# A change to a kernel

A Trainium2 kernel in raw Bass. Each change is traced through the code before it is run; then its result is given, and at the end why.

## The inputs

From the reference program:

~~~python
D_MODEL = 1024
BATCH = 1
SEQ = 256
DEPTH = 2
GRID_W = 64
CTX_LEN = 256
N_MIXERS = 3
N_MOD = 9
NORM_EPS = 1e-6
D_FF = 2816
FFT_GROUPS = 8
FFT_GROUP_W = D_MODEL // FFT_GROUPS
RET_HEADS = D_MODEL // 256
RET_DK = D_MODEL // RET_HEADS
RET_DV = 2 * RET_DK
RET_HK = RET_HEADS * RET_DK
RET_HV = RET_HEADS * RET_DV
RET_CHUNK = 128
ROPE_BASE = 10000.0
ROPE_FREQS = RET_DK // 4
S5_GROUP = 16
S5_GROUPS = D_MODEL // S5_GROUP
S5_STATE = 64
S5_DT_MIN = 0.001
S5_DT_MAX = 0.1
S5_C_STD = 0.5
N_FNET = (DEPTH + 2) // N_MIXERS
N_RET = (DEPTH + 1) // N_MIXERS
N_S5 = DEPTH // N_MIXERS
D_MIX = D_MODEL
SSD_INNER = D_MIX // 2
SSD_HEAD_DIM = 64
SSD_HEADS = SSD_INNER // SSD_HEAD_DIM
SSD_GROUPS = 2
SSD_STATE = 128
SSD_CONV = 4
SSD_CHUNK = 128
SSD_XBC = SSD_INNER + 2 * SSD_GROUPS * SSD_STATE
POOL_WIDTH = D_MIX // 4
POOL_GROUPS = 4
POOL_GROUP_DIM = POOL_WIDTH // POOL_GROUPS
ATTN_WIDTH = D_MIX - SSD_INNER - POOL_WIDTH
ATTN_HEAD_DIM = 64
ROPE_THETA = 500000.0
def setup_inputs(seed=0):
    out = dict(first_inputs(seed))
    for name, value in second_inputs(seed + 1).items():
        if name != "x":
            out[name + "_2"] = value
    return out
def setup_inputs(seed=0):
    import zlib
    import numpy as np
    out = dict(_drawn_inputs(seed))
    spreads = {}
    factors = {'norm_g': 3.113, 'conv_b_2': 4.713, 'd_skip_2': 2.803}
    for name, (base, spread) in spreads.items():
        noise = np.random.default_rng([zlib.crc32(name.encode()), seed]).standard_normal(out[name].shape)
        drawn = base * np.exp(spread * noise) if base else spread * noise
        out[name] = jnp.asarray(drawn.astype(out[name].dtype))
    for name, factor in factors.items():
        out[name] = (out[name] * factor).astype(out[name].dtype)
    return out
~~~

## The kernel

This version passes the check below. Parts that the changes do not touch are left out, as marked.

~~~python
import math
import numpy as np
import concourse.bass as bass
from concourse import mybir
from contextlib import ExitStack
P = 128
D = 1024
DT = D // P
SEQ = 256
NTOK = 2 * SEQ
DFF = 2816
FT = DFF // P
# ... lines 13 to 34 left out
class Gemm:
    def __init__(self, name, n, ks, src, tokens, mode="feature", act="u", evac=None, k_outer=False, riders=0,
                 rider_src=None, first=0, **more):
        self.name, self.n, self.ks, self.src, self.tokens = name, n, ks, src, tokens
        self.mode, self.act, self.evac, self.k_outer = mode, act, evac, k_outer
        self.riders, self.rider_src, self.first = riders, rider_src, first
# ... lines 41 to 46 stand in the diff
        if self.k_outer and isinstance(it, int) and it == 0:
            return [("main", p, s, k) for s, k in zip(starts, self.ks) for p in range(2)] + ride
        main = [("main", p, s, k) for p in range(2) for s, k in zip(starts, self.ks)]
        if not main or not ride:
            return main + ride
        assert len(main) == len(ride)
        return [unit for both in zip(main, ride) for unit in both]
    def closes(self, it, kind, pair):
        return 1 + max(u for u, (what, p, _, _) in enumerate(self.order(it)) if (what, p) == (kind, pair))
    def counts(self):
        out = {"unit": self.n * self.units, "unit_div": self.n * self.units // RING,
               "rider": self.n * self.riders}
        if self.ks:
            out["pair"] = self.n
        if self.evac == "swiglu":
# ... lines 62 to 67 stand in the diff
        self.kind, self.c, self.more, self.name = kind, counts, more, kind
    def counts(self):
        return self.c
class Tally:
    def __init__(self):
        self.n = {}
    def __getitem__(self, k):
        return self.n.get(k, 0)
# ... lines 76 to 78 left out
    def enter(self, layer, stages):
        self.start, self.per = dict(self.n), {}
        for s in stages:
            for k, v in s.counts().items():
                self.per[k] = self.per.get(k, 0) + v
        for k, v in self.per.items():
            self.n[k] = layer * v + self.start.get(k, 0)
# ... lines 86 to 89 left out
def loop(eng, a, b, body):
    if b - a == 1:
        body(a)
    elif b > a:
# ... lines 94 to 142 left out
def build(nc, T):
# ... lines 144 to 153 left out
    def stats(tokens, source, half=False, of="h"):
        c = {"stat": 1} if source == "gemm" else {"stat": 1, "sq": 4, "sum": 2}
        return Stage("stats", c, tokens=tokens, source=source, half=half)
    def rider_cols(i, piece, tile=0):
        return in_turn(T["w_mod"][i], piece * 3 * D + tile * P)
# ... lines 159 to 166 stand in the diff
                tokens = NTOK if i == 0 or piece < 2 else SEQ
                if (i, piece) != (0, 0):
                    out.append(stats(tokens, "gemm"))
                out.append(Stage("apply", {"xr": DT, "uhi": DT, "ulo": DT}, tokens=tokens, mod=True, piece=piece))
                if piece != 1:
# ... lines 172 to 174 left out
                    parts = [(6, rider_cols(*ahead[0]), coef_stage(*ahead[0]), (ahead[0][1], 0))] if ahead else []
                    if (i, piece) == (0, 0):
                        parts = [(2, rider_cols(0, 0, 16), coef_stage(0, 0, (16, 24)), (0, 16))] + parts
                    parts.append((FT // 2 - sum(p[0] for p in parts), None, None, None))
                    for n, src, after, brings in parts:
                        out.append(Gemm("up", n, [4, 4], two_halves(w, DFF, at), tokens, evac="swiglu",
                                        k_outer=at == 0, waits="ulo" if at == 0 else None, wide=True, first=at,
                                        riders=2 if src else 0, rider_src=src, brings=brings))
# ... lines 183 to 185 left out
                    more = dict(riders=6, rider_src=rider_cols(*ahead[1]), brings=(ahead[1][1], 0)) if len(ahead) == 2 else {}
                    out.append(Gemm("down", 2, [4, 4, 4, 4, 3, 3], in_turn(T["ffn_w_out"][i, j]), tokens, act="g",
                                    evac="resid", waits="g", wide=True, piece=piece, **more))
                    if len(ahead) == 2:
                        out.append(coef_stage(*ahead[1]))
                elif i == 0:
                    out.append(Stage("fourier", {"fl": 16}, tokens=tokens))
                    out.append(Gemm("fnet", 2, [4, 4], in_turn(T["fnet_w_out"][0]), tokens, evac="resid",
                                    waits="fl", piece=1))
                else:
                    w = T["ret_w_in"][0]
                    out.append(Gemm("q", 2, [4, 4], in_turn(w), SEQ, evac="to_q", k_outer=True, waits="ulo"))
                    out.append(Gemm("k", 2, [4, 4], in_turn(w, D), NTOK, evac="to_k"))
                    out.append(Gemm("v", 4, [4, 4], in_turn(w, 2 * D), NTOK, mode="tokens", evac="to_v"))
                    out.append(Gemm("gate", 4, [4, 4], in_turn(w, 4 * D), SEQ, evac="to_gate"))
                    out.append(Stage("retention", {"mix_lo": RET_HEADS}))
                    out.append(Gemm("ret_out", 2, [4, 4, 4, 4], in_turn(T["ret_w_out"][0]), SEQ, evac="resid",
                                    waits="mix_lo", view="ret", piece=1))
        out.append(stats(SEQ, "gemm"))
        out.append(Stage("final", {"post": DT}))
        return out
    def block2(l):
        w = lambda name: T[name][l]
        wi = w("w_in_2")
        fixed = lambda cols: (lambda it, pair, k0, kt: rows(wi)[:, k0:k0 + kt, cols[pair]:cols[pair] + UCOLS])
# ... lines 211 to 218 stand in the diff
                    stats(SEQ, "gemm", half=True, of="f"), Stage("post", {"post": DT, "px": DT}, gain=post)]
        return ffn(1, "pre1", "post1") + [
            stats(SEQ, "post"), Stage("apply", {"xr": DT, "uhi": DT, "ulo": DT}, tokens=SEQ, gain="mix_pre"),
            Gemm("z", 1, [4, 4], in_turn(wi, 0), SEQ, evac="to_z", k_outer=True, waits="ulo"),
            Gemm("pool_v", 1, [4, 4], fixed((1544, 2312)), SEQ, mode="tokens", evac="to_pool_v"),
            Gemm("q_k", 1, [4, 4], fixed((1800, 2056)), SEQ, evac="to_q_k"),
            Gemm("xbc", 2, [4, 4], in_turn(wi, 512), SEQ, evac="to_xbc"),
            Stage("mixer", {"mix_lo": 3}),
            Gemm("mix_out", 2, [4, 4], in_turn(w("w_out_2")), SEQ, evac="store", waits="mix_lo"),
            stats(SEQ, "gemm", of="f"), Stage("post", {"post": DT, "px": DT}, gain="mix_post")
        ] + ffn(2, "pre2", "post2")
    def follower(stages, j):
        return next((s for s in stages[j + 1:] if isinstance(s, Gemm)), None)
    ctx = ExitStack()
    with ctx:
# ... lines 234 to 236 left out
        def sb(name, shape, dt=f32):
            return ctx.enter_context(nc.sbuf_tensor(name, shape, dt))
        def sem(name):
            return ctx.enter_context(nc.semaphore(name))
        h = sb("h", [P, DT, NTOK])
        f_out = h[:, :, SEQ:NTOK]
        u_hi, u_lo = sb("u_hi", [P, DT, NTOK], f32r), sb("u_lo", [P, DT, NTOK], f32r)
        raw = sb("raw", [P, RING, KT_MAX * UCOLS])
        w_hi = sb("w_hi", [P, RING, KT_MAX * UCOLS], f32r)
        w_lo = sb("w_lo", [P, RING, KT_MAX * UCOLS], f32r)
        ones = sb("ones", [P, P])
        acc = sb("acc", [P, 2, NTOK])
        rstd = sb("rstd", [P, NTOK])
        tmp1, tmp2 = sb("tmp1", [P, 2, NTOK]), sb("tmp2", [P, 2, NTOK])
        vec = sb("vec", [P, VEC_N])
        lvec = sb("lvec", [P, LAYER_N])
        mod = sb("mod", [P, 3, 24, 2])
# ... lines 254 to 259 stand in the diff
        g_hi, g_lo = overlay([("g_hi", [P, FT, NTOK], f32r), ("g_lo", [P, FT, NTOK], f32r)])
        dft, dft_hi, dft_lo, ab_hi, ab_lo = overlay([
            ("dft", [P, 5, SEQ], f32), ("dft_hi", [P, 5, SEQ], f32r), ("dft_lo", [P, 5, SEQ], f32r),
            ("ab_hi", [P, 2, NTOK], f32r), ("ab_lo", [P, 2, NTOK], f32r)])
        rq, rk, rv, rg, rtab, decay, weighted, lgam = overlay([
            ("rq", [P, DT, SEQ], f32), ("rk", [P, DT, NTOK], f32), ("rv", [P, 4, 2 * D], f32),
            ("rg", [P, 16, SEQ], f32), ("rtab", [P, 1664], f32), ("decay_w", [P, 4, SEQ], f32),
            ("weighted", [P, 4, SEQ], f32), ("lgam", [P, 64], f32)])
        ro = tmp1[:, :, :].rearrange("p a (b n) -> p (a b) n", n=SEQ)
        rt = tmp2[:, :, :].rearrange("p a (b n) -> p (a b) n", n=SEQ)
# ... lines 270 to 291 left out
        ps = ctx.enter_context(nc.psum_tensor("ps", [P, 8, 512], f32))
# ... lines 293 to 295 left out
        def lv(name, a=0, n=1):
            return lvec[:, LAYER_AT[name] + a:LAYER_AT[name] + a + n]
# ... lines 298 to 300 left out
        banks01_read = sem("banks01_read")
        banks23_read = sem("banks23_read")
        x_landed = sem("x_landed")
# ... lines 304 to 317 left out
        sums_ready = sem("sums_ready")
        stat_ready = sem("stat_ready")
        root_ready = sem("root_ready")
        rstd_ready = sem("rstd_ready")
        scaled_ready = sem("scaled_ready")
        u_hi_ready = sem("u_hi_ready")
# ... lines 324 to 329 stand in the diff
        post_ready = sem("post_ready")
        post_scaled_ready = sem("post_scaled_ready")
        dft_hi_ready = sem("dft_hi_ready")
        dft_lo_ready = sem("dft_lo_ready")
        ab_ready = sem("ab_ready")
# ... lines 335 to 402 left out
        def begun(value):
            return not isinstance(value, int) or value > 0
# ... lines 405 to 424 left out
        def sp_gemm(sp, g, t):
            def turn(it):
                for u, (kind, pair, k0, kt) in enumerate(g.order(it)):
# ... lines 428 to 431 left out
                    src = (g.src(it, pair, k0, kt) if kind == "main" else
                           g.rider_src(it * (g.riders // 2) + pair // 2, pair % 2, k0, kt))
                    sp.dma_start(dst, src).then_inc(raw_landed[slot], 16)
            turn(0)
            loop(sp, 1, g.n, turn)
        def split_hi(act, g, t, it, u):
# ... lines 438 to 443 left out
            act.activation(w_hi[:, slot, 0:cols], raw[:, slot, 0:cols], ACT.Copy).then_inc(hi_ready, 1)
        def split_lo(dve, g, t, it, u):
# ... lines 446 to 448 left out
            dve.tensor_tensor(w_lo[:, slot, 0:cols], raw[:, slot, 0:cols], w_hi[:, slot, 0:cols].bitcast(f32),
                              ALU.subtract).then_inc(lo_ready, 1)
        def stream(eng, g, t, nxt, split, evacuate, turn_rows=None):
            t_next = {"unit": t["unit"] + g.n * g.units, "unit_div": t["unit_div"] + g.n * (g.units // RING)}
            def turn(it):
                last = isinstance(it, int) and it == g.n - 1
                for u in range(g.units):
# ... lines 456 to 458 left out
                    elif not last:
                        split(eng, g, t, it + 1, v - g.units)
                    elif nxt is not None:
                        split(eng, nxt, t_next, 0, v - g.units)
                    kind, pair = g.order(it)[u][:2]
                    if g.closes(it, kind, pair) == u + 1:
                        if kind == "main":
                            evacuate(eng, g, t, it, pair)
                        elif turn_rows:
# ... lines 468 to 472 left out
        def dve_turn_rows(dve, g, t, it, r):
            if begun(it * g.units + t["unit"] + g.closes(it, "rider", r)):
                dve.wait_ge(unit_used, it * g.units + t["unit"] + g.closes(it, "rider", r))
            if begun(it * g.riders + r + t["rider"] - 1):
                dve.wait_ge(parts_added, it * g.riders + r + t["rider"] - 1)
# ... lines 478 to 481 left out
            ins.then_inc(rows_turned, 1)
            dve.wait_ge(rows_turned, it * g.riders + r + t["rider"] + 1)
            piece, j0 = g.more["brings"]
            four = turned[:, r % 2, :, 0:4].rearrange("p j (s x) -> p j s x", x=2)
            dve.tensor_tensor(mod[:, piece, bass.ds((it * g.riders + r) * 2 + j0, 2), :], four[:, :, :, 0],
                              four[:, :, :, 1], ALU.add).then_inc(parts_added, 1)
        def complete(eng, g, t, it, pair):
            if begun(it * g.units + t["unit"] + g.closes(it, "main", pair)):
                eng.wait_ge(unit_used, it * g.units + t["unit"] + g.closes(it, "main", pair))
        def blocks(g, pair):
            return ps[:, 2 * pair:2 * pair + 2, 0:g.tokens]
        def act_evacuate(act, g, t, it, pair):
            done = read[pair]
# ... lines 495 to 504 stand in the diff
                    act.activation(hi[:, bass.ds((it + g.first) * 2, 2), 0:g.tokens], tmp2[:, :, 0:g.tokens],
                                   ACT.Copy).then_inc(g_hi_ready, 1)
                return
            if g.squares:
                act.wait_ge(done, it + t["pair"] + 1)
                act_square(act, f_out if g.evac == "store" else h, g.tokens, 2 * it + pair, t)
                return
            complete(act, g, t, it, pair)
            func = ACT.Silu if g.evac in ("to_gate", "to_z") else ACT.Copy
            if g.evac == "to_v":
                src = ps[:, 2 * pair:2 * pair + 2, :].rearrange("p b (c n) -> p (b c) n", c=2)
                dst = rv[:, :, bass.ds(it * 2 * UCOLS + pair * UCOLS, UCOLS)]
            elif g.evac == "to_pool_v":
                src = ps[:, 2 * pair, :].rearrange("p (c n) -> p c n", c=2)
                dst = (pool_u, att_v)[pair][:, :, :]
            elif g.evac == "to_q_k":
                src, dst = blocks(g, pair), qk[:, 2 * pair:2 * pair + 2, :]
            elif g.evac == "to_xbc":
                src, dst = blocks(g, pair), xpad[:, tile2, 3:3 + SEQ]
            else:
                to = {"to_q": rq, "to_k": rk, "to_gate": rg, "to_z": zs}[g.evac]
                src, dst = blocks(g, pair), to[:, tile2, 0:g.tokens]
            act.activation(dst, src, func).then_inc(done, 1)
# ... lines 528 to 540 stand in the diff
                    dve.tensor_tensor(lo[:, two, 0:g.tokens], tmp2[:, :, 0:g.tokens],
                                      hi[:, two, 0:g.tokens].bitcast(f32), ALU.subtract
                                      ).then_inc(g_lo_ready, 1)
                return
            if g.squares and 2 * it + pair >= 2:
                dve_add_squares(dve, g.tokens, 2 * it + pair - 1, t)
            if g.evac == "store":
                complete(dve, g, t, it, pair)
                dve.tensor_copy(f_out[:, bass.ds(it * 4 + 2 * pair, 2), :], blocks(g, pair)).then_inc(done, 1)
            elif g.evac == "resid":
                complete(dve, g, t, it, pair)
                for b in range(2):
                    for s in range(g.tokens // SEQ):
                        tile, tok = it * 4 + 2 * pair + b, slice(s * SEQ, (s + 1) * SEQ)
                        ins = dve.scalar_tensor_tensor(h[:, tile, tok], ps[:, 2 * pair + b, tok],
                                                       mod[:, g.more["piece"], 16 + tile, s:s + 1], h[:, tile, tok],
                                                       ALU.mult, ALU.add)
                ins.then_inc(done, 1)
        def pe_gemm(pe, g, t):
            def turn(it):
                for u, (kind, pair, k0, kt) in enumerate(g.order(it)):
                    slot = u % RING
                    if kind == "main" and k0 == 0:
                        if begun(it + t["pair"]):
                            pe.wait_ge(read[pair], it + t["pair"])
                    if kind == "rider" and k0 == 0:
                        if it_is_first(it) and pair == 0 and begun(t["stat"]):
                            pe.wait_ge(root_ready, t["stat"])
                        if begun(it * g.riders + pair + t["rider"] - 1):
                            pe.wait_ge(rows_turned, it * g.riders + pair + t["rider"] - 1)
                    pe.wait_ge(lo_ready, it * g.units + u + t["unit"] + 1)
                    final = k0 + kt == sum(g.ks)
                    if kind == "rider":
                        for k in range(kt):
                            for w in (w_hi, w_lo):
                                ins = pe.matmul(ps[:, 4 + pair % 2, 0:UCOLS], cond_cols[:, 4 * (k0 + k):4 * (k0 + k) + P],
                                                w[:, slot, k * UCOLS:(k + 1) * UCOLS],
                                                start=k0 + k == 0 and w is w_hi,
                                                stop=k0 + k == DT - 1 and w is w_lo)
                    elif g.mode == "tokens":
                        for tb in range(g.tokens // P):
                            out = ps[:, 2 * pair + tb // 2, (tb % 2) * UCOLS:(tb % 2 + 1) * UCOLS]
                            for k in range(kt):
                                if tb == 0 and it_is_first(it):
# ... lines 585 to 591 left out
                    else:
                        for b in range(2):
                            out = ps[:, 2 * pair + b, 0:g.tokens]
                            for k in range(kt):
                                if b == 0 and it_is_first(it):
                                    arrived(pe, g, t, k0 + k)
                                hi, lo = operand(g, k0 + k)
                                cols = slice(k * UCOLS + b * P, k * UCOLS + b * P + P)
                                for n, (w, a) in enumerate(((w_hi, hi), (w_hi, lo), (w_lo, hi))):
# ... lines 601 to 606 stand in the diff
            return isinstance(it, int) and it == 0
        def arrived(pe, g, t, k):
            what = g.more.get("waits")
            if what == "ulo":
                if begun(t["ulo"] - DT + k + 1):
                    pe.wait_ge(u_lo_ready, t["ulo"] - DT + k + 1)
            elif what == "g" and k in (0, 19, 20):
                if begun(t["g"] - (FT // 2) + k // 2 + 1 if k else t["g"] - 2):
                    pe.wait_ge(g_lo_ready, t["g"] - (FT // 2) + k // 2 + 1 if k else t["g"] - 2)
            elif what == "fl" and k == 0:
                pe.wait_ge(f_lo_ready, 16)
            elif what == "mix_lo" and k == 0:
                if begun(t["mix_lo"]):
                    pe.wait_ge(mix_lo_ready, t["mix_lo"])
        def act_square(act, source, n, m, t):
            first_pair = isinstance(m, int) and m == 0
            if not first_pair and m >= 2:
                act.wait_ge(sums_ready, t["sum"] + m - 1)
            out = acc if first_pair else tmp1
            act.activation(out[:, :, 0:n], source[:, 2 * m:2 * m + 2, 0:n], ACT.Square
                           ).then_inc(squares_ready, 1)
        def dve_add_squares(dve, n, m, t):
            dve.wait_ge(squares_ready, t["sq"] + m + 1)
# ... lines 630 to 642 stand in the diff
            act.activation(rstd[:, 0:n], ps[:, STAT, 0:n], ACT.Sqrt, scale=four / D,
                           bias=eps[:, 1:2] if four == 4.0 else eps[:, 0:1]).then_inc(root_ready, 1)
        def dve_stats(dve, g, t):
            n = g.more["tokens"]
            if g.more["source"] != "gemm":
                for m in (1, 2):
                    dve_add_squares(dve, n, m, t)
            dve.wait_ge(root_ready, t["stat"] + 1)
            dve.reciprocal(rstd[:, 0:n], rstd[:, 0:n]).then_inc(rstd_ready, 1)
        def pe_stats(pe, g, t):
            n, more = g.more["tokens"], g.more["source"] != "gemm"
            sums, squares = (t["sum"] + 2, t["sq"] + 4) if more else (t["sum"], t["sq"])
            pe.wait_ge(sums_ready, sums)
            for i in range(2):
                pe.matmul(ps[:, STAT, 0:n], ones[:, :], acc[:, i, 0:n], start=i == 0, stop=False)
            pe.wait_ge(squares_ready, squares)
            for i in range(2):
                ins = pe.matmul(ps[:, STAT, 0:n], ones[:, :], tmp1[:, i, 0:n], start=False, stop=i == 1)
            ins.then_inc(stat_ready, 1)
        def act_apply(act, g, t):
            n = g.more["tokens"]
            if g.more.get("mod"):
                if begun(t["coef"]):
                    act.wait_ge(coef_ready, t["coef"])
            for k in range(DT):
                act.wait_ge(scaled_ready, t["xr"] + k + 1)
                if begun(t["ulo"] + k - 1):
                    act.wait_ge(u_lo_ready, t["ulo"] + k - 1)
                for out in (tmp1[:, k % 2, :], u_hi[:, k, :]):
                    if g.more.get("mod"):
                        for s in range(n // SEQ):
                            tok = slice(s * SEQ, (s + 1) * SEQ)
                            ins = act.activation(out[:, tok], tmp2[:, k % 2, tok], ACT.Identity,
                                                 scale=coef[:, g.more["piece"], k, s:s + 1],
                                                 bias=mod[:, g.more["piece"], k, s:s + 1])
                    else:
# ... lines 679 to 684 stand in the diff
                dve.wait_ge(rstd_ready, t["stat"])
            def scaled(k):
                if begun(t["uhi"] + k - 1):
                    dve.wait_ge(u_hi_ready, t["uhi"] + k - 1)
                dve.tensor_tensor(tmp2[:, k % 2, 0:n], h[:, k, 0:n], rstd[:, 0:n], ALU.mult
                                  ).then_inc(scaled_ready, 1)
            scaled(0)
            for k in range(DT):
                if k + 1 < DT:
                    scaled(k + 1)
                dve.wait_ge(u_hi_ready, t["uhi"] + k + 1)
                dve.tensor_tensor(u_lo[:, k, 0:n], tmp1[:, k % 2, 0:n], u_hi[:, k, 0:n].bitcast(f32),
                                  ALU.subtract).then_inc(u_lo_ready, 1)
        def dve_post(dve, g, t, first=False):
            if begun(t["stat"]):
                dve.wait_ge(rstd_ready, t["stat"])
            for k in range(DT + 1):
                if k < DT:
                    if begun(t["post"] + k - 1):
                        dve.wait_ge(post_ready, t["post"] + k - 1)
                    dve.tensor_tensor(tmp2[:, k % 2, 0:SEQ], f_out[:, k, :], rstd[:, 0:SEQ], ALU.mult
                                      ).then_inc(post_scaled_ready, 1)
                if k > 0:
                    if begun(t["px"] + k):
                        dve.wait_ge(post_scaled_ready, t["px"] + k)
                    dve.scalar_tensor_tensor(h[:, k - 1, 0:SEQ], tmp2[:, (k - 1) % 2, 0:SEQ],
                                             lv(g.more["gain"], k - 1), h[:, k - 1, 0:SEQ], ALU.mult, ALU.add
                                             ).then_inc(post_ready, 1)
        def dve_coef(dve, g, t, order):
            i, piece, (j0, j1) = g.more["layer"], g.more["piece"], g.more["parts"]
            m, c = mod[:, piece, :, :], coef[:, piece, :, :]
            if begun(t["rider"]):
                dve.wait_ge(parts_added, t["rider"])
            bias = vecs("b_mod", i * 72 + piece * 24 + j0, j1 - j0).unsqueeze(2).to_broadcast([P, j1 - j0, 2])
# ... lines 719 to 721 left out
            if j0 == 0:
                gain = vecs("norm_g", (i * 3 + piece) * 8, 8).unsqueeze(2).to_broadcast([P, DT, 2])
                ins = dve.scalar_tensor_tensor(c, m[:, 8:16, :], 1.0, gain, ALU.add, ALU.mult)
# ... lines 725 to 735 left out
        def pe_fourier(pe, t):
            def step1(j):
                g, s = j // 2, j % 2
                if begun(t["ulo"]):
                    pe.wait_ge(u_lo_ready, t["ulo"])
# ... lines 741 to 743 left out
                for tb in range(2):
                    tok = slice(s * SEQ + tb * P, s * SEQ + (tb + 1) * P)
                    for n, (a, w) in enumerate(((u_hi, dft_hi), (u_hi, dft_lo), (u_lo, dft_hi))):
# ... lines 747 to 767 left out
        def act_fourier(act, t):
            act.wait_ge(dft_landed, 16)
            act.activation(dft_hi[:, :, :], dft[:, :, :], ACT.Copy).then_inc(dft_hi_ready, 1)
            def take_ab(j):
# ... lines 772 to 774 left out
                act.activation(ab_hi[:, j % 2, :], ps[:, 5 + j % 2, :], ACT.Copy).then_inc(ab_hi_ready, 1)
            take_ab(0)
            for j in range(16):
# ... lines 778 to 781 left out
                act.activation(u_hi[:, g, tok], ps[:, j % 2, 0:SEQ], ACT.Copy).then_inc(f_hi_ready, 1)
        def dve_fourier(dve, t):
# ... lines 784 to 786 left out
            def take_ab(j):
                dve.wait_ge(ab_hi_ready, j + 1)
                dve.tensor_tensor(ab_lo[:, j % 2, :], ps[:, 5 + j % 2, :], ab_hi[:, j % 2, :].bitcast(f32),
                                  ALU.subtract).then_inc(ab_lo_ready, 1)
            take_ab(0)
            for j in range(16):
# ... lines 793 to 796 left out
                dve.tensor_tensor(u_lo[:, g, tok], ps[:, j % 2, 0:SEQ], u_hi[:, g, tok].bitcast(f32),
                                  ALU.subtract).then_inc(f_lo_ready, 1)
# ... lines 799 to 804 left out
        def pe_retention(pe, t):
            if begun(t["pair"]):
                pe.wait_ge(banks01_read, t["pair"])
            if begun(t["pair"]):
                pe.wait_ge(banks23_read, t["pair"])
# ... lines 810 to 815 left out
            def scores(hd):
                pe.wait_ge(roped, 2 * DT)
# ... lines 818 to 869 left out
        def dve_retention(dve, t, order):
# ... lines 871 to 888 left out
            for hd in range(RET_HEADS):
# ... lines 890 to 918 left out
                dve.tensor_tensor(ret_view(u_lo)[:, four, :], ro, ret_view(u_hi)[:, four, :].bitcast(f32),
                                  ALU.subtract).then_inc(mix_lo_ready, 1)
# ... lines 921 to 923 left out
        def pe_mixer(pe, t, l):
            if begun(t["pair"]):
                pe.wait_ge(banks01_read, t["pair"])
            if begun(t["pair"]):
                pe.wait_ge(banks23_read, t["pair"])
# ... lines 929 to 1028 left out
        def act_mixer(act, t, l):
            act.wait_ge(dtw_landed, 16 * (l + 1))
            act.activation(dtw_hi[:, :], dtw[:, :], ACT.Copy).then_inc(dtw_hi_ready, 1)
# ... lines 1032 to 1040 left out
            act.activation(sm("neg_a")[:, 0, :], lv("a_log", 0, 8), ACT.Exp).then_inc(dt_exp_ready, 1)
            act.wait_ge(xtok_ready, l + 1)
            act.activation(xtok[:, :, :], ps[:, 4:6, :], ACT.Copy).then_inc(xtok_copied, 1)
            act.wait_ge(pool_out_taken, l + 1)
            act.activation(u_hi[:, 4:6, 0:SEQ], mixf[:, 4:6, :], ACT.Copy).then_inc(mix_hi_ready, 1)
# ... lines 1046 to 1063 left out
            squares = xtok[:, :, :].rearrange("p a (b n) -> p (a b) n", b=2)
            act.wait_ge(y_gated, l + 1)
            act.activation(squares, mixf[:, 0:4, :], ACT.Square).then_inc(ssd_squares_ready, 1)
# ... lines 1067 to 1070 left out
            act.activation(u_hi[:, 0:4, 0:SEQ], mixf[:, 0:4, :], ACT.Copy).then_inc(mix_hi_ready, 1)
        def dve_mixer(dve, t, l, order):
# ... lines 1073 to 1075 left out
            if begun(t["pair"]):
                dve.wait_ge(banks01_read, t["pair"])
            if begun(t["pair"]):
                dve.wait_ge(banks23_read, t["pair"])
# ... lines 1080 to 1123 left out
            def split(a, b, n):
                dve.wait_ge(mix_hi_ready, RET_HEADS + 3 * l + n)
                dve.tensor_tensor(u_lo[:, a:b, 0:SEQ], mixf[:, a:b, :], u_hi[:, a:b, 0:SEQ].bitcast(f32),
                                  ALU.subtract).then_inc(mix_lo_ready, 1)
# ... lines 1128 to 1166 left out
            for j in range(4):
                ins = dve.scalar_tensor_tensor(mixf[:, j, :], cx[:, j, :], lv("d_skip", j),
# ... lines 1169 to 1176 left out
            order.link(dve.reciprocal(rstd[:, 0:SEQ], rstd[:, 0:SEQ]))
            order.link(dve.tensor_tensor(mixf[:, 0:4, :], mixf[:, 0:4, :],
                                         rstd[:, 0:SEQ].unsqueeze(1).to_broadcast([P, 4, SEQ]), ALU.mult))
            for j in range(4):
                ins = dve.tensor_scalar(mixf[:, j, :], mixf[:, j, :], lv("ssd_norm", j), None, ALU.mult)
# ... lines 1182 to 1186 left out
        def _(sp):
            t = Tally()
            sp.dma_start(h[:, :, :], rows(T["xT"])).then_inc(x_landed, 16)
            for g in first:
                if isinstance(g, Gemm):
                    sp_gemm(sp, g, t)
                t.add(g)
            with sp.Fori(0, LAYERS2) as l:
                stages = block2(l)
                t.enter(l, stages)
                for g in stages:
                    if isinstance(g, Gemm):
# ... lines 1199 to 1201 left out
            if begun(t["post"]):
                sp.wait_ge(post_ready, t["post"])
# ... lines 1204 to 1206 left out
        def _(pool):
            pool.memset(ones[:, :], 1.0)
            pool.memset(eps[:, 0:1], EPS)
            pool.memset(eps[:, 1:2], 4.0 * EPS).then_inc(setup_ready, 1)
        @block.scalar
        def _(act):
# ... lines 1213 to 1216 left out
            act.activation(cond[:, :, :], cond[:, :, :], ACT.Silu).then_inc(cond_silu_ready, 1)
            act.wait_ge(cond_silu_ready, 1)
            for i in range(5):
                ins = act.activation(cond_hi[:, i, :, :, 0], cond[:, :, :], ACT.Copy)
            ins.then_inc(cond_ready, 1)
            t = Tally()
            first_tables = next(g for g in first if g.kind == "apply" and g.more["piece"] == 1)
            gemm0 = follower(first, -1)
            for u in range(RING):
# ... lines 1226 to 1232 stand in the diff
                    if g.more["piece"] == 1:
                        act.wait_ge(stat_ready, t["stat"])
                        if g is first_tables:
                            act.dma_start(dft[:, :, :], T["dft"]).then_inc(dft_landed, 16)
                        else:
                            act.dma_start(rtab[:, :], T["ret_tables"]).then_inc(ret_landed, 16)
                    act_apply(act, g, t)
                elif g.kind == "fourier":
                    act_fourier(act, t)
                elif g.kind == "retention":
                    act_retention(act, t)
                elif g.kind == "final":
                    act.dma_start(tables[:, :], T["tables2"]).then_inc(tables_landed, 16)
                t.add(g)
            with act.Fori(0, LAYERS2) as l:
                stages = block2(l)
                t.enter(l, stages)
                if begun(t["post"]):
                    act.wait_ge(post_ready, t["post"])
# ... lines 1252 to 1255 left out
                    act.dma_start(poolw[r, g // 2, r], T["pool_w_2"][l, g]).then_inc(poolw_landed, 16)
                act.dma_start(dtw[:, :].rearrange("p (k n) -> p k n", n=8),
                              rows(T["w_in_2"][l])[:, :, 1536:1544]).then_inc(dtw_landed, 16)
                for u in range(RING):
                    split_hi(act, follower(stages, -1), t, 0, u)
# ... lines 1261 to 1271 stand in the diff
        @block.vector
        def _(dve):
            order = Order(dve, dve_order)
            t = Tally()
            dve.wait_ge(vec_landed, 16)
            dve.wait_ge(cond_ready, 1)
            for i in range(5):
                ins = dve.tensor_tensor(cond_hi[:, i, :, :, 1], cond[:, :, :], cond_hi[:, i, :, :, 0].bitcast(f32),
                                        ALU.subtract)
            ins.then_inc(cond_lo_ready, 1)
            for u in range(RING):
                split_lo(dve, follower(first, -1), {"unit": 0, "unit_div": 0}, 0, u)
# ... lines 1284 to 1289 stand in the diff
                    dve_coef(dve, g, t, order)
                elif g.kind == "apply":
                    dve_apply(dve, g, t)
                elif g.kind == "fourier":
                    dve_fourier(dve, t)
                elif g.kind == "retention":
                    dve_retention(dve, t, order)
                elif g.kind == "final":
                    if begun(t["stat"]):
                        dve.wait_ge(rstd_ready, t["stat"])
                    for k in range(DT):
                        if begun(k - 1):
                            dve.wait_ge(post_ready, k - 1)
                        order.link(dve.tensor_tensor(tmp2[:, k % 2, 0:SEQ], h[:, k, 0:SEQ], rstd[:, 0:SEQ], ALU.mult))
                        dve.tensor_scalar(h[:, k, 0:SEQ], tmp2[:, k % 2, 0:SEQ], vecs("final_g", k), None, ALU.mult
                                          ).then_inc(post_ready, 1)
                    dve.memset(poolw[:, :, :], 0.0).then_inc(poolw_zeroed, 1)
                t.add(g)
            with dve.Fori(0, LAYERS2) as l:
                stages = block2(l)
                t.enter(l, stages)
                order.enter(l, ORDER_DVE)
                for u in range(RING):
                    split_lo(dve, follower(stages, -1), t, 0, u)
# ... lines 1314 to 1324 stand in the diff
                        dve_mixer(dve, t, l, order)
                    t.add(g)
                order.leave(LAYERS2)
        @block.tensor
        def _(pe):
            t = Tally()
            pe.wait_ge(setup_ready, 1)
            for g in first:
                if g is follower(first, -1):
                    pe.wait_ge(cond_lo_ready, 1)
                if isinstance(g, Gemm):
                    pe_gemm(pe, g, t)
                elif g.kind == "stats":
                    pe_stats(pe, g, t)
                elif g.kind == "fourier":
                    pe_fourier(pe, t)
                elif g.kind == "retention":
                    pe_retention(pe, t)
                t.add(g)
            with pe.Fori(0, LAYERS2) as l:
                stages = block2(l)
                t.enter(l, stages)
                for g in stages:
                    if isinstance(g, Gemm):
                        pe_gemm(pe, g, t)
                    elif g.kind == "stats":
                        pe_stats(pe, g, t)
                    elif g.kind == "mixer":
                        pe_mixer(pe, t, l)
                    t.add(g)
def kernel(**inputs):
# ... lines 1356 to 1375 left out
    arrays = {
        "xT": _np.concatenate([a["x"][0].T, a["ctx"][0].T], axis=1),
        "cond": _np.stack([a["c"][0].reshape(DT, P).T, a["c_ctx"].reshape(DT, P).T], axis=2),
# ... lines 1379 to 1388 left out
    T = {k: nc.dram_tensor("in_" + k, v.shape, f, kind="ExternalInput").ap() for k, v in arrays.items()}
    T["outT"] = nc.dram_tensor("outT", (D, SEQ), f, kind="ExternalOutput").ap()
# ... lines 1391 to 1393 left out
~~~

## The check

Each version is built for the chip and then run in the instruction-level simulator with its race detector on. The run must end, and the outputs must be finite and agree with the reference within bounds. A version can fail by a data race, a semaphore race, a deadlock, NaN or inf, wrong values, a read of memory that it has not written, or a refusal by the build. The simulator fills memory that was never written with NaN and refuses most reads of bytes that still belong to an earlier tile. The race detector takes semaphore waits and drains, with what follows from them, as order. Queue order serves between TensorE's matmuls and transposes, except in the row-tile case below; on another engine it does not order a compute instruction's write after an earlier compute instruction's read, whatever the distance. It also counts as data races, when nothing orders them, two engines on one PSUM bank and 32-partition quadrant, reads included; two matmuls from different row tiles of one tiling mode into one bank and quadrant; and two Pool instructions in which different Q7 cores both read or both write the same 16 partitions, the cores being counted from each operand's start partition. A wait on an engine's compute instruction covers its earlier compute instructions. Most reads of SBUF or PSUM bytes last written under another tensor's name are refused, padding included.

## Change 1, to the kernel above

~~~diff
--- before.py
+++ after.py
@@ -41,6 +41,7 @@
         self.more, self.kind = more, "gemm"
         self.units = 2 * len(ks) + 2 * riders
         self.squares = evac in ("resid", "store")
+        self.norm_after = more.get("norm_after", False)
     def order(self, it):
         starts = [sum(self.ks[:i]) for i in range(len(self.ks))]
         ride = [("rider", r, s, 4) for r in range(self.riders) for s in (0, 4)]
@@ -62,6 +63,8 @@
             out["g"] = self.n
         if self.squares:
             out["sq"], out["sum"] = 4, 2
+        if self.norm_after:
+            out["stat"], out["normed"] = 1, self.n
         return out
 class Stage:
     def __init__(self, kind, counts, **more):
@@ -159,8 +162,10 @@
     def coef_stage(i, piece, parts=(0, 24)):
         return Stage("coef", {"coef": 1}, layer=i, piece=piece, parts=parts)
     def block1():
-        out = [stats(NTOK, "load"), Gemm("mod", 4, [], None, NTOK, riders=2, rider_src=rider_cols(0, 0),
-                    brings=(0, 0)),
+        out = [Stage("squares", {"sq": 4, "sum": 2}),
+               Gemm("mod", 2, [], None, NTOK, riders=2, rider_src=rider_cols(0, 0), brings=(0, 0)),
+               stats(NTOK, "gemm"),
+               Gemm("mod", 2, [], None, NTOK, riders=2, rider_src=rider_cols(0, 0, 8), brings=(0, 8)),
                coef_stage(0, 0, (0, 16))]
         for i in range(2):
             for piece in range(3):
@@ -211,8 +216,8 @@
         def ffn(n, pre, post):
             gate, up = w(f"ff{n}_w_gate_2"), w(f"ff{n}_w_up_2")
             pick = lambda it, pair, k0, kt: rows((gate, up)[pair])[:, k0:k0 + kt, bass.ds(it * UCOLS, UCOLS)]
-            return [stats(SEQ, "post"), Stage("apply", {"xr": DT, "uhi": DT, "ulo": DT}, tokens=SEQ, gain=pre),
-                    Gemm("up", 11, [4, 4], pick, SEQ, evac="swiglu", k_outer=True, waits="ulo",
+            return [Stage("gain", {"uhi": DT, "ulo": DT, "sq": 4, "sum": 2}, gain=pre),
+                    Gemm("up", 11, [4, 4], pick, SEQ, evac="swiglu", k_outer=True, waits="ulo", norm_after=True,
                          wide=False),
                     Gemm("down", 2, [4, 4, 4, 4, 3, 3], in_turn(w(f"ff{n}_w_down_2")), SEQ, act="g", evac="store",
                          waits="g", wide=False),
@@ -254,6 +259,7 @@
         coef = sb("coef", [P, 3, DT, 2])
         cond_cols = sb("cond_cols", [P, 5 * DT * 4], f32r)
         cond_hi = cond_cols[:, :].rearrange("p (g k s x) -> p g k s x", g=5, s=2, x=2)
+        root_of_eps = sb("root_of_eps", [P, 1])
         turned = sb("turned", [P, 2, 2, 32])
         cond = sb("cond", [P, DT, 2])
         eps = sb("eps", [P, 2])
@@ -324,6 +330,8 @@
         u_lo_ready = sem("u_lo_ready")
         g_hi_ready = sem("g_hi_ready")
         g_lo_ready = sem("g_lo_ready")
+        a_normed = sem("a_normed")
+        b_normed = sem("b_normed")
         rows_turned = sem("rows_turned")
         parts_added = sem("parts_added")
         coef_ready = sem("coef_ready")
@@ -495,10 +503,14 @@
             tile2 = bass.ds(it * 4 + 2 * pair, 2)
             if g.evac == "swiglu":
                 if pair == 0:
-                    complete(act, g, t, it, 0)
-                    if begun(it + t["pair"]):
-                        act.wait_ge(banks23_read, it + t["pair"])
-                    act.activation(tmp1[:, :, 0:g.tokens], blocks(g, 0), ACT.Silu).then_inc(done, 1)
+                    if g.norm_after:
+                        act.wait_ge(a_normed, it + t["normed"] + 1)
+                        act.activation(tmp1[:, :, 0:g.tokens], tmp1[:, :, 0:g.tokens], ACT.Silu).then_inc(done, 1)
+                    else:
+                        complete(act, g, t, it, 0)
+                        if begun(it + t["pair"]):
+                            act.wait_ge(banks23_read, it + t["pair"])
+                        act.activation(tmp1[:, :, 0:g.tokens], blocks(g, 0), ACT.Silu).then_inc(done, 1)
                 else:
                     act.wait_ge(banks23_read, it + t["pair"] + 1)
                     hi = g_hi if g.more["wide"] else g2_hi
@@ -528,13 +540,27 @@
         def dve_evacuate(dve, g, t, it, pair):
             done = read[pair]
             if g.evac == "swiglu":
+                per_token = rstd[:, 0:g.tokens].unsqueeze(1).to_broadcast([P, 2, g.tokens])
+                if pair == 0 and g.norm_after:
+                    complete(dve, g, t, it, 0)
+                    if it_is_first(it):
+                        dve.wait_ge(rstd_ready, t["stat"] + 1)
+                    if begun(it + t["pair"]):
+                        dve.wait_ge(banks23_read, it + t["pair"])
+                    dve.tensor_tensor(tmp1[:, :, 0:g.tokens], blocks(g, 0), per_token, ALU.mult
+                                      ).then_inc(a_normed, 1)
                 if pair == 1:
                     complete(dve, g, t, it, 1)
-                    dve.wait_ge(banks01_read, it + t["pair"] + 1)
                     if begun(it + t["g"]):
                         dve.wait_ge(g_lo_ready, it + t["g"])
-                    dve.tensor_tensor(tmp2[:, :, 0:g.tokens], blocks(g, 1), tmp1[:, :, 0:g.tokens],
-                                      ALU.mult).then_inc(done, 1)
+                    b = blocks(g, 1)
+                    if g.norm_after:
+                        b = tmp2[:, :, 0:g.tokens]
+                        dve.tensor_tensor(b, blocks(g, 1), per_token, ALU.mult).then_inc(b_normed, 1)
+                        dve.wait_ge(b_normed, it + t["normed"] + 1)
+                    dve.wait_ge(banks01_read, it + t["pair"] + 1)
+                    dve.tensor_tensor(tmp2[:, :, 0:g.tokens], b, tmp1[:, :, 0:g.tokens], ALU.mult
+                                      ).then_inc(done, 1)
                     dve.wait_ge(g_hi_ready, it + t["g"] + 1)
                     hi, lo = (g_hi, g_lo) if g.more["wide"] else (g2_hi, g2_lo)
                     two = bass.ds((it + g.first) * 2, 2)
@@ -601,6 +627,8 @@
                                     ins = pe.matmul(out, w[:, slot, cols], a, start=k0 + k == 0 and n == 0,
                                                     stop=final and k == kt - 1 and n == 2)
                     ins.then_inc(unit_used, 1)
+                    if g.norm_after and it_is_first(it) and u == 1:
+                        pe_stats(pe, stats(g.tokens, "gemm"), t)
             turn(0)
             loop(pe, 1, g.n, turn)
         def it_is_first(it):
@@ -630,13 +658,12 @@
             if m == 2:
                 dve.wait_ge(sums_ready, t["sum"] + 1)
             dve.tensor_tensor(acc[:, :, 0:n], acc[:, :, 0:n], tmp1[:, :, 0:n], ALU.add).then_inc(sums_ready, 1)
+        def act_load_root(act):
+            act.activation(root_of_eps[:, :], eps[:, 0:1], ACT.Sqrt)
         def act_stats(act, g, t):
             src, n = g.more["source"], g.more["tokens"]
-            for m in range(4 if src != "gemm" else 0):
-                if src == "load" and m == 0:
-                    act.wait_ge(x_landed, 16)
-                if src == "post":
-                    act.wait_ge(post_ready, t["post"] - DT + 2 * m + 2)
+            for m in range(4 if src == "post" else 0):
+                act.wait_ge(post_ready, t["post"] - DT + 2 * m + 2)
                 act_square(act, h, n, m, t)
             act.wait_ge(stat_ready, t["stat"] + 1)
             four = 4.0 if g.more.get("half") else 1.0
@@ -679,6 +706,22 @@
                         ins = act.activation(out[:, 0:n], tmp2[:, k % 2, 0:n], ACT.Copy,
                                              scale=lv(g.more["gain"], k))
                 ins.then_inc(u_hi_ready, 1)
+        def act_gain(act, g, t):
+            for k in range(DT):
+                if begun(t["post"] - DT + k + 1):
+                    act.wait_ge(post_ready, t["post"] - DT + k + 1)
+                act.activation(u_hi[:, k, 0:SEQ], h[:, k, 0:SEQ], ACT.Copy, scale=lv(g.more["gain"], k)
+                               ).then_inc(u_hi_ready, 1)
+                if k % 2 == 1:
+                    act_square(act, h, SEQ, k // 2, t)
+        def dve_gain(dve, g, t):
+            for k in range(DT):
+                dve.wait_ge(u_hi_ready, t["uhi"] + k + 1)
+                dve.scalar_tensor_tensor(u_lo[:, k, 0:SEQ], h[:, k, 0:SEQ], lv(g.more["gain"], k),
+                                         u_hi[:, k, 0:SEQ].bitcast(f32), ALU.mult, ALU.subtract
+                                         ).then_inc(u_lo_ready, 1)
+                if k in (3, 5):
+                    dve_add_squares(dve, SEQ, k // 2, t)
         def dve_apply(dve, g, t):
             n = g.more["tokens"]
             if begun(t["stat"]):
@@ -1226,7 +1269,14 @@
                 split_hi(act, gemm0, {"unit": 0, "unit_div": 0}, 0, u)
             for j, g in enumerate(first):
                 if isinstance(g, Gemm):
+                    if g.squares:
+                        act_load_root(act)
                     stream(act, g, t, follower(first, j), split_hi, act_evacuate)
+                elif g.kind == "squares":
+                    act.wait_ge(x_landed, 16)
+                    for m in range(4):
+                        act_square(act, h, NTOK, m, t)
+                    act_load_root(act)
                 elif g.kind == "stats":
                     act_stats(act, g, t)
                 elif g.kind == "apply":
@@ -1261,11 +1311,17 @@
                 act.wait_ge(lvec_landed, 16 * (l + 1))
                 for j, g in enumerate(stages):
                     if isinstance(g, Gemm):
+                        if g.squares:
+                            act_load_root(act)
+                        if g.norm_after:
+                            act_stats(act, stats(g.tokens, "gemm"), t)
                         stream(act, g, t, follower(stages, j), split_hi, act_evacuate)
                     elif g.kind == "stats":
                         act_stats(act, g, t)
                     elif g.kind == "apply":
                         act_apply(act, g, t)
+                    elif g.kind == "gain":
+                        act_gain(act, g, t)
                     elif g.kind == "mixer":
                         act_mixer(act, t, l)
                     t.add(g)
@@ -1284,6 +1340,9 @@
             for j, g in enumerate(first):
                 if isinstance(g, Gemm):
                     stream(dve, g, t, follower(first, j), split_lo, dve_evacuate, dve_turn_rows)
+                elif g.kind == "squares":
+                    for m in (1, 2):
+                        dve_add_squares(dve, NTOK, m, t)
                 elif g.kind == "stats":
                     dve_stats(dve, g, t)
                 elif g.kind == "coef":
@@ -1314,11 +1373,15 @@
                 dve.wait_ge(lvec_landed, 16 * (l + 1))
                 for j, g in enumerate(stages):
                     if isinstance(g, Gemm):
+                        if g.norm_after:
+                            dve_stats(dve, stats(g.tokens, "gemm"), t)
                         stream(dve, g, t, follower(stages, j), split_lo, dve_evacuate, dve_turn_rows)
                     elif g.kind == "stats":
                         dve_stats(dve, g, t)
                     elif g.kind == "apply":
                         dve_apply(dve, g, t)
+                    elif g.kind == "gain":
+                        dve_gain(dve, g, t)
                     elif g.kind == "post":
                         dve_post(dve, g, t)
                     elif g.kind == "mixer":
~~~

### Trace

1. The hunks in order.
- `Gemm` gains `norm_after`, and its counts gain `stat` 1 and `normed` n.
- `block1`: the load stats become a `squares` stage, `mod` with n=2, stats(NTOK, "gemm"), then a second `mod` with n=2 at columns 8*P on, `brings=(0, 8)`.
- `ffn`: stats and apply become a `gain` stage plus `up` with `norm_after`.
- New buffer `root_of_eps` [P,1]; new semaphores `a_normed`, `b_normed`.
- Swiglu evacuation: DVE scales PSUM by `rstd` into `tmp1`/`tmp2`, and ACT applies Silu in place.
- `pe_gemm` calls `pe_stats` after unit 1 of turn 0.
- `act_load_root` is new; `act_stats` loses its "load" branch.
- `act_gain` and `dve_gain` are new; the engine loops dispatch all of these.

2. Rider columns. `dve_turn_rows` writes `mod` at `(it*riders + r)*2 + j0`. The first gemm gives j = 0, 2, 4, 6 and the second 8, 10, 12, 14, so parts 0 to 15 are covered as before. A turn steps by two riders of 256 columns, four riders make 1024 columns, and the second source starts at tile 8, which is 1024. The offsets agree.

3. Scaling after the matmul. The gate is rstd·W(gain·h), and rstd is per token, hence along the free axis of a feature-major output. `per_token` broadcasts [P, n] over two blocks. Each multiply takes one PSUM input and one SBUF input, which is legal on VectorE. The values are right.

4. `up` in the loop, turn 0. With `k_outer` the order is (p0,k0), (p1,k0), (p0,k4), (p1,k4); pair 0 closes at 3 and pair 1 at 4. Could `pe_stats` after u=1 deadlock? ACT sits in `act_stats` until `stat_ready`, so units 0 and 1 must already be split. They are split by the preceding gemm's stream, or at the loop head by `for u in range(RING)`. The sums and squares come from `gain`, earlier on both engines. With `gain` already added, `t["sum"]` and `t["sq"]` are the full counts, and `t["stat"]+1` matches the gemm's own `stat`. No cycle appears.

5. `tmp1` at turn 0: PE reads it in `pe_stats`, and DVE overwrites it only after `rstd_ready`, which follows root, then stat, then PE. On turn 5, `banks23_read >= it + t["pair"]` covers the old product's read. ACT waits `a_normed` at it+1; the product waits `banks01_read`. For `tmp2`, the `g_lo_ready` wait precedes the write, and `b_normed` precedes its reread. Turn 10 repeats this with 11 per gemm, matching `normed`.

6. `act_gain` overwrites `u_hi`, `acc` and `tmp1` behind `post_ready`, which follows the previous stats. `dve_gain` waits on each `u_hi_ready`. The gain path is closed.

7. `act_load_root` in `squares` reads `eps[:, 0:1]`, which Pool writes before `setup_ready`. The earlier `eps` read in `act_stats` came after `stat_ready`, and PE had waited on `setup_ready`. Now ACT has waited on `x_landed`, `cond_silu_ready` and DVE's `sums_ready`. No printed wait among those leads to Pool. Lines 1213 to 1216 of the ACT block are left out and might hold such a wait. On the printed lines this read is unordered with the memset.

8. The moved stats beside `mod`. Which bank is `STAT`? The constant is left out. Riders write `ps[:, 4 + pair % 2, ...]`, and before the first rider, pair 0 (bank 4), PE waits `root_ready` at `t["stat"]`. That semaphore marks ACT's read of `ps[:, STAT]` and has no other evident bearing on a rider. Bank 5 would conflict with the riding `down` gemm, whose last rider (r=5, bank 5) is turned at unit 23, while the first matmul of PE's next stats needs only the sum DVE adds at unit 22. Rider 4, in bank 4, is turned at unit 19, before that sum. Bank 4 therefore fits; this is an inference from the printed waits.

9. With bank 4, the first `mod` by hand: n=2, two riders, four units a turn. Riders: it=0 r0 bank 4, r1 bank 5; it=1 r0 bank 4, r1 bank 5. Before it=1 r1, PE waits `rows_turned >= 1*2 + 1 + 0 - 1`, which is 2: only the two riders of it=0. DVE's turn of it=1 r0 raises it to 3, and PE does not wait for 3. Next comes `pe_stats`, with `sums_ready >= 2` and `squares_ready >= 4`, both produced in the `squares` stage before any rider was turned. So PE can start writing `ps[:, STAT, 0:512]` while DVE still turns bank 4.

10. Could `lo_ready` supply the order? PE's last unit needs `lo_ready` 8. In `stream`, the split stands before the turn in each trip. With RING 4, the eighth split occurs at it=0, u=3; with RING 2, at it=1, u=1, just before the turn. Neither follows the read. In the old order the load stats preceded all riders, and the rider's `root_ready` wait covered the bank. The moved call has lost that side: stats now follow a rider without a wait for its turn.

11. The Trainium skill's PSUM page states that a TensorE write and a VectorE read in one bank and quadrant at once raise a collision, so the bank needs a semaphore. Here the `start=True` matmul can also overwrite rider results. The second `mod` waits `root_ready` 1, which protects only the opposite direction.

12. Weighing. The gain path and the scaled swiglu close. Two places lack order at the kernel's start: the `eps` read (subject to four unseen lines) and, on the inferred bank, stats over the last bank-4 rider. Both are missing orders between engines, independent of loop trips. Wrong values could follow the second, but the race detector would meet the unordered access first. The forecast is a data race, most likely the PSUM bank shared by the statistics and the riders.

Verdict before the run: it fails with a data race (chance of passing: 8 in 100).

### Result

The version failed with a data race.

~~~text
PsumBankConflict: PSUM bank conflict (core 0): DVE READ(ps) and the earlier PE WRITE(ps) both use PSUM bank 4, partitions 0-31, and nothing orders them: the earlier instruction is PE instruction #65 and engine DVE is only synchronized with PE instructions through #48.
Prior Instruction I-8828 :  PE Matmult wait:S[sums_ready]>=2 out=[dt.float32@ps_set+2048:[[4096, 128], [1, 512]]] in=[dt.float32@acc_set:[[1024, 128], [1, 512]], dt.float32@ones_set:[[128, 128], [1, 128]]] start_tensor_calc=True stop_tensor_calc=False tile_size=(128, 128) tile_position=(0, 0) 
Current Instruction I-5060 : DVE StreamTranspose wait:S[parts_added]>=1 out=[dt.float32@turned_set:[[128, 32], [1, 64]]] in=[dt.float32@ps_set+2048:[[4096, 32], [128, 2], [1, 32]]] 
~~~

## Trying a fix

Step 9 found this fault. The message confirms bank 4: PE #65 is the first statistics matmul behind `sums_ready` 2, and the DVE StreamTranspose behind `parts_added` 1 turns rider it=1, r=0. PE needs all 4 `rows_turned` counts first. Step 7's `eps` read gets a `setup_ready` wait as well.

~~~diff
--- before.py
+++ after.py
@@ -1274,4 +1274,5 @@
                     stream(act, g, t, follower(first, j), split_hi, act_evacuate)
                 elif g.kind == "squares":
+                    act.wait_ge(setup_ready, 1)
                     act.wait_ge(x_landed, 16)
                     for m in range(4):
@@ -1399,4 +1400,6 @@
                     pe_gemm(pe, g, t)
                 elif g.kind == "stats":
+                    if begun(t["rider"]):
+                        pe.wait_ge(rows_turned, t["rider"])
                     pe_stats(pe, g, t)
                 elif g.kind == "fourier":
~~~

At the first statistics `t["rider"]` is 4, so every turn of the first `mod` precedes the write to bank 4. DVE turns those riders inside `stream`, before `dve_stats`, and needs nothing from `pe_stats`, so no cycle arises. Later stages of `first` only repeat counts already due. The Pool wait cannot block, since its memsets wait for nothing printed. What remains is a fault hidden in the gain path or in left-out lines. Chance of passing: 83 in 100.

The patched version passed the check.

The run confirms the cure for the bank 4 conflict in the simulator; the patched version was not run on a chip. "PE needs all 4 `rows_turned` counts" overstates: 3 cover bank 4, the fourth is bank 5's. "Only repeat counts already due" is false: after the riding `down`, rider 5's turn was not yet due. That turn reads bank 5, so there too the wait asks for more than bank 4 needs. The `setup_ready` wait was not tested alone.

## Why change 1 failed

The deciding rule is in the check and on the Trainium skill's PSUM page: two engines on one bank and quadrant must be ordered by a semaphore, whatever bytes they touch. Before the change the load statistics preceded all riders in PE's queue, and `root_ready` held the first rider behind ACT's read. A chip is exposed too: the statistics matmul can overwrite the rider's sums or collide with the read (not run).

The trace in hindsight. The forecast was right. Steps 8 to 10 decided it, and they hold.

Step 8 inferred bank 4, because `STAT`'s value is left out; the message settles it. Step 10 took two values of `RING`, also left out.

Step 7's doubt about `eps` rested on left-out lines. The failing run reported no such race, and the patched version added a wait there together with the other one.

To carry over. When a stage moves to the other side of work that shares its PSUM bank, check the wait in the new direction: the old semaphore may guard only the stage's read before the other's write. Here no rider between the bank's last rider and the statistics waited for that rider's turn.
